# A change to a kernel

A Trainium2 kernel in Tile for eight cores. Each change is traced through the code before it is run; then its result is given, and at the end why.

## The inputs

From the reference program:

~~~python
D_MODEL = 1024
BATCH = 1
SEQ = 512
DEPTH = 1
FOX_HEADS = 8
FOX_HEAD_DIM = D_MODEL // 16
GLA_HEADS = 4
GLA_HEAD_K = D_MODEL // 16
GLA_HEAD_V = D_MODEL // 8
GLA_GATE_RANK = 16
GLA_GATE_TAU = 16.0
GLA_CHUNK = 64
Q_BLOCK = 128
FOX_W = FOX_HEADS * FOX_HEAD_DIM
GLA_KW = GLA_HEADS * GLA_HEAD_K
GLA_VW = GLA_HEADS * GLA_HEAD_V
D_MIX = FOX_W + GLA_VW
IN_SPLITS = (FOX_W, FOX_W, FOX_W, FOX_HEADS, GLA_KW, GLA_KW, GLA_VW, GLA_VW, GLA_GATE_RANK)
D_IN = FOX_W * 3 + FOX_HEADS + GLA_KW * 2 + GLA_VW * 2 + GLA_GATE_RANK
N_MEM = 256
MEM_HEADS = 4
MEM_HEAD_DIM = D_MODEL // MEM_HEADS
D_FF = 2816
MACARON_W = 0.5
RMS_EPS = 1e-6
kernel_name = "fox_gla_hymba_macaron_sandwich_layer"
_drawn_inputs = setup_float32
def setup_float32(seed: int = 0) -> dict:
    key = jax.random.key(0)
    ks = jax.random.split(key, 24)
    L = DEPTH
    return {
        "x": jax.random.normal(ks[0], (BATCH, SEQ, D_MODEL), jnp.float32),
        "mem": jax.random.normal(ks[1], (BATCH, N_MEM, D_MODEL), jnp.float32),
        "ffn1_g_pre": _gain(ks[2], (L, D_MODEL)),
        "ffn1_w_gu": _normal(ks[3], (L, D_MODEL, 2 * D_FF), D_MODEL ** -0.5),
        "ffn1_w_down": _normal(ks[4], (L, D_FF, D_MODEL), D_FF ** -0.5),
        "ffn1_g_post": _gain(ks[5], (L, D_MODEL)),
        "mix_g_pre": _gain(ks[6], (L, D_MODEL)),
        "mix_w_in": _normal(ks[7], (L, D_MODEL, D_IN), D_MODEL ** -0.5),
        "mix_w_a2": _normal(ks[8], (L, GLA_GATE_RANK, GLA_KW), GLA_GATE_RANK ** -0.5),
        "mix_b_a": _normal(ks[9], (L, GLA_KW), 0.1),
        "mix_b_f": _normal(ks[10], (L, FOX_HEADS), 0.1),
        "mix_g_gla": _gain(ks[11], (L, GLA_VW)),
        "mix_w_out": _normal(ks[12], (L, D_MIX, D_MODEL), D_MIX ** -0.5),
        "mix_g_post": _gain(ks[13], (L, D_MODEL)),
        "mem_g_pre": _gain(ks[14], (L, D_MODEL)),
        "mem_g_kv": _gain(ks[15], (L, D_MODEL)),
        "mem_w_q": _normal(ks[16], (L, D_MODEL, D_MODEL), D_MODEL ** -0.5),
        "mem_w_kv": _normal(ks[17], (L, D_MODEL, 2 * D_MODEL), D_MODEL ** -0.5),
        "mem_w_o": _normal(ks[18], (L, D_MODEL, D_MODEL), D_MODEL ** -0.5),
        "mem_g_post": _gain(ks[19], (L, D_MODEL)),
        "ffn2_g_pre": _gain(ks[20], (L, D_MODEL)),
        "ffn2_w_gu": _normal(ks[21], (L, D_MODEL, 2 * D_FF), D_MODEL ** -0.5),
        "ffn2_w_down": _normal(ks[22], (L, D_FF, D_MODEL), D_FF ** -0.5),
        "ffn2_g_post": _gain(ks[23], (L, D_MODEL)),
    }
def setup_float32(seed=0):
    import zlib
    import numpy as np
    out = dict(_drawn_inputs(seed))
    spreads = {}
    factors = {'ffn1_g_pre': 3.118,
     'ffn1_g_post': 4.366,
     'mix_b_a': 2.702,
     'mix_b_f': 4.321,
     'mix_g_gla': 5.984,
     'mix_g_post': 3.968,
     'mem_g_pre': 5.087,
     'mem_g_kv': 3.385,
     'mem_g_post': 17.116,
     'ffn2_g_pre': 31.357,
     'ffn2_g_post': 45.922}
    for name, (base, spread) in spreads.items():
        noise = np.random.default_rng([zlib.crc32(name.encode()), seed]).standard_normal(out[name].shape)
        drawn = base * np.exp(spread * noise) if base else spread * noise
        out[name] = __import__('jax').numpy.asarray(drawn.astype(out[name].dtype))
    for name, factor in factors.items():
        out[name] = (out[name] * factor).astype(out[name].dtype)
    return out
def setup_inputs():
    return {k: jnp.asarray(v).astype(jnp.bfloat16) for k, v in setup_float32(0).items()}
~~~

## The kernel

This version passes the check below. Lines that stand in the diff are not repeated here, as marked.

~~~python
import numpy as np
import ml_dtypes
from concourse import mybir, bass
BF = mybir.dt.bfloat16
F32 = mybir.dt.float32
F16 = mybir.dt.float16
ACT = mybir.ActivationFunctionType
ALU = mybir.AluOpType
EPS = 1e-6
G8 = [list(range(8))]
C4 = ("core_a", "core_b")
C8 = ("core_a", "core_b", "hbm")
def input_shard_spec():
    return {
        "mix_w_a2": (None, None, C4),
        "mix_b_a": (None, C4),
        "mix_b_f": (None, C8),
    }
def consts():
    i = np.arange(128)
# ... lines 21 to 27 stand in the diff
    with (
        tc.sbuf_pool(name="sb", bufs=1) as sb,
        tc.psum_pool(name="ps", bufs=1) as ps,
        tc.manual_schedule(engines={mybir.EngineType.PE, mybir.EngineType.SP, mybir.EngineType.DVE, mybir.EngineType.Activation}),
    ):
        build(tc, nc, ins, outs, sb, ps)
def build(tc, nc, ins, outs, sb, ps):
    V, S, P, T, SP = nc.vector, nc.scalar, nc.gpsimd, nc.tensor, nc.sync
    lo, hi = slice(0, 64), slice(64, 128)
    uid = [0]
    def nm(s):
        uid[0] += 1
        return f"{s}_{uid[0]}"
    def tl(shape, dt, name, tag=None):
        return sb.tile(shape, dt, name=name, tag=tag or name)
    def psb(b, shape=None, dt=F32):
        return ps.tile(shape or [128, 512], dt, name=nm("p"), tag=f"b{b}")
    def after(inst, dep):
        tc.add_manual_dep(inst.ins, dep.ins.name, mybir.DependencyInfo(mybir.DependencyClass.Sync, mybir.DependencyReason.DATA), reason="pace")
    hr = [tl([128, 8, 64], F16, f"hr{t}") for t in range(3)]
    ur = [tl([128, 8, 4, 64], F16, f"ur{j}") for j in range(2)]
    orc = tl([128, 8, 64], F16, "orc")
    kvr = tl([128, 8, 512], F16, "kvr")
    id_np, msk_np, pair_np = consts()
    id_d = nc.inline_tensor(id_np, name="idc")
    msk_d = nc.inline_tensor(msk_np, name="mskc")
    pair_d = nc.inline_tensor(pair_np, name="pairc")
    id16t = tl([128, 128], F16, "id16t")
# ... lines 56 to 63 stand in the diff
    V.memset(warm[:], 0.0)
    def preload(func):
        S.activation(warm[:], warm[:], func)
    zer = tl([128, 512], BF, "zer")
    V.memset(zer[:], 0.0)
    def heat(n, b):
        d = psb(b)
# ... lines 71 to 90 stand in the diff
        for g in range(2):
            for k in range(0, 8, 4):
                SP.dma_start(out=w[:, g, k:k + 4], in_=src[:, g, k:k + 4, bass.ds(pid * 352, 352)])
        return w
    def load_down(name, t):
        src = ins[name][0].rearrange("(R h) n -> h R n", R=8)
        m = 128 if t < 2 else 96
        w = tl([128, 8, 1024], BF, f"{name}{t}", f"dn{t}")
        return w, [
# ... lines 100 to 165 stand in the diff
        sems=14,
    ) as cc:
        sem = iter(cc.sems)
        def send(dst, src, **kw):
# ... lines 170 to 239 stand in the diff
                    out=uT[:, 4 * j:4 * j + 4, :].rearrange("p (c h) t -> p c h t", h=2),
                    in0=pt[:].rearrange("p (c h) t -> p c h t", h=2),
                    in1=gT[:, g:g + 8].rearrange("p (h c) -> p c h", h=2)[:, 2 * j:2 * j + 2, :].unsqueeze(3).broadcast_to([128, 2, 2, 64]),
                    op=ALU.mult,
                )
                if gather is not None:
                    send(gather[j][:].rearrange("p r k t -> p r (k t)"), uT[:, 4 * j:4 * j + 4, :].rearrange("p k t -> p (k t)"), repeat="R p f -> S p R f")
            return h, uT, last
        KS = [0, 4, 1, 5, 2, 6, 3, 7]
        slot = {k: s for s, k in enumerate(KS)}
# ... lines 250 to 290 stand in the diff
        for k in range(0, 8, 4):
            SP.dma_start(out=wgr[:, k:k + 4, :], in_=win_s[:, k:k + 4, 2568:3080])
        wout = tl([128, 8, 1024], BF, "wout", "wo")
        src = ins["mix_w_out"][0].rearrange("(g R p) n -> g p R n", g=2, p=64)
# ... lines 295 to 317 stand in the diff
            for j, k in enumerate(KS):
                T.matmul(pp[:], lhsT=w[:, k, :], rhs=urv(k), start=(j == 0), stop=(j == 7))
        def v_proj(i):
            for j, k in enumerate(KS):
                for b in range(2):
                    T.matmul(pv[b * 64:(b + 1) * 64, i, :], lhsT=ur[slot[k] // 4][:, 2 * i + b, slot[k] % 4, :], rhs=wv[:, k, :], start=(j == 0), stop=(j == 7))
        v_proj(0)
        v_proj(1)
        sp = tl([128, 512], F32, "sp", "ta")
        cs = tl([128, 512], F32, "cs")
        S.activation(sp[:], pz[:], ACT.Softplus, bias=nbfa[:], scale=-1.0)
        preload(ACT.Exp)
        V.tensor_tensor_scan(out=cs[:], data0=reset[:], data1=sp[:], initial=0.0, op0=ALU.mult, op1=ALU.subtract)
        cbc = tl([128, 512], F32, "cbc")
        V.tensor_copy(cbc[lo, :], cs[lo, :])
        P.tensor_copy(cbc[hi, :], cs[lo, :])
        fq = tl([64, 512], F16, "fq")
        fk = tl([64, 512], F16, "fk")
        S.activation(fk[:], pb[lo, :], ACT.Copy)
        eb = tl([128, 512], F32, "eb", "sg")
        enb = tl([128, 512], F32, "enb", "tb")
        S.activation(enb[hi, :], cs[hi, :], ACT.Exp, scale=-1.0 / 16)
        S.activation(eb[hi, :], cs[hi, :], ACT.Exp, scale=1.0 / 16)
        S.activation(fq[:], pa[lo, :], ACT.Copy, scale=-0.125)
        qd = tl([128, 512], F32, "qd")
        kd = tl([128, 512], F32, "kd")
        qh = tl([128, 512], F16, "qh", "hs0")
        ke = tl([128, 512], F16, "ke", "hs2")
        dsc = tl([128, 64, 8], F32, "dsc")
        vv = tl([128, 4, 128], F16, "vv")
        V.tensor_tensor(out=kd[hi, :], in0=pb[hi, :], in1=enb[hi, :], op=ALU.mult)
        V.scalar_tensor_tensor(out=qd[hi, :], in0=pa[hi, :], scalar=0.125, in1=eb[hi, :], op0=ALU.mult, op1=ALU.mult)
        dec = eb[hi, :].rearrange("p (c t) -> p c t", c=8)[:, :, 63:64]
        P.tensor_tensor(out=ke[hi, :].rearrange("p (c t) -> p c t", c=8), in0=kd[hi, :].rearrange("p (c t) -> p c t", c=8), in1=dec.broadcast_to([64, 8, 64]), op=ALU.mult)
        P.tensor_copy(dsc[hi], eb[hi, :].rearrange("p (c t) -> p t c", c=8)[:, 63:64, :].broadcast_to([64, 64, 8]))
        P.memset(dsc[hi, :, 0:1], 0.0)
        P.tensor_copy(qh[hi, :], qd[hi, :])
        scs = []
        for i in range(4):
            n = (i + 1) * 128
            sc = psb([0, 6, 7, 1][i])
# ... lines 359 to 372 stand in the diff
            ss = tl([128, 512], F32, nm("ss"), f"ss{i % 2}")
            mx = tl([128, 1], F32, nm("mx"), f"mx{i}")
            V.tensor_tensor_reduce(out=ss[:, 0:n], in0=scs[i][:, 0:n], in1=cbc[:, 0:n], scale=1.0, scalar=3e38, op0=ALU.add, op1=ALU.min, accum_out=mx[:])
            pr = tl([128, 512], F16, nm("pr"), ["pr0", "pr1", "pr2", "hs1"][i])
            ls = tl([128, 1], F32, nm("ls"), f"ls{i}")
            S.activation(pr[:, 0:n], ss[:, 0:n], ACT.Exp, bias=mx[:], scale=-1.0, accum_out=ls[:])
            prs.append(pr)
            lss.append(ls)
        def recip(i):
            rl = tl([128, 1], F32, nm("rl"), f"rl_{i}")
            V.reciprocal(rl[:], lss[i][:])
            dg = tl([128, 128], F16, nm("dg"), f"dg{i}")
            V.tensor_scalar(out=dg[:], in0=id16, scalar1=rl[:], scalar2=None, op0=ALU.mult)
            dgs.append(dg)
        pts = [None] * 4
        def turn(i):
            pT = psb([2, 6, 7, 1][i])
            for j in range(i + 1):
                T.matmul(pT[:, j * 128:(j + 1) * 128], lhsT=prs[i][:, j * 128:(j + 1) * 128], rhs=dgs[i][:], start=True, stop=True)
            pts[i] = (pT, tl([128, 512], F16, nm("pTs"), ["pTs0", "pTs1", "junk", "junk2"][i]))
# ... lines 393 to 462 stand in the diff
        grf = grp[hi].rearrange("p r t -> p (r t)")
# ... lines 464 to 478 stand in the diff
        T.matmul(pr_[hi].rearrange("p h t -> p (h t)"), lhsT=ones[lo, :], rhs=dh[:].rearrange("p h t -> p (h t)"), start=True, stop=True)
        V.tensor_tensor(
            out=orc[hi].rearrange("p (h j) t -> p h j t", j=2),
            in0=og[hi].rearrange("p (h j) t -> p h j t", j=2),
            in1=pr_[hi].unsqueeze(2).broadcast_to([64, 4, 2, 64]),
            op=ALU.mult,
# ... lines 485 to 520 stand in the diff
            for m in range(4):
                for j, k in enumerate(KS):
                    T.matmul(pq[:, m, :], lhsT=wq_[k // 4][:, k % 4, (hh * 4 + m) * 128:(hh * 4 + m + 1) * 128], rhs=u2T[:, slot[k], :], start=(j == 0), stop=(j == 7))
            V.tensor_scalar(out=qm[:, hh * 4:hh * 4 + 4], in0=pq[:], scalar1=1.0 / 16, scalar2=None, op0=ALU.mult)
        nmx = tl([128, 2], F32, "mem_nmx")
        pe = tl([128, 2, 256], F16, "mem_p", "pr0")
        lm = tl([128, 2], F32, "mem_l")
        rm = tl([128, 2], F32, "mem_r")
        PT = tl([128, 2, 2, 128], F16, "PT", "pr1")
        om = tl([128, 8, 64], F16, "om", "pTs0")
        pSs = []
        for hh in range(2):
            pS = psb(6 + hh, [128, 256])
            pSs.append(pS)
            for k in range(2):
                for par in range(2):
                    R = (hh * 2 + par) * 2 + k
                    T.matmul(pS[par * 64:(par + 1) * 64, :], lhsT=qm[:, R, :], rhs=kvr[:, R, 0:256], start=(k == 0), stop=(k == 1))
        for hh in range(2):
            V.tensor_reduce(out=nmx[:, hh:hh + 1], in_=pSs[hh][:], axis=mybir.AxisListType.X, op=ALU.max, negate=True)
            S.activation(pe[:, hh, :], pSs[hh][:], ACT.Exp, bias=nmx[:, hh:hh + 1], accum_out=lm[:, hh:hh + 1])
        preload(ACT.Silu)
        pPTs = []
        for hh in range(2):
            V.reciprocal(rm[:, hh:hh + 1], lm[:, hh:hh + 1])
            dg = tl([128, 128], F16, nm("dg"), f"dg{hh}")
            V.tensor_scalar(out=dg[:], in0=id16, scalar1=rm[:, hh:hh + 1], scalar2=None, op0=ALU.mult)
            pPT = psb(hh, [128, 2, 128])
            for i in range(2):
                T.matmul(pPT[:, i, :], lhsT=pe[:, hh, i * 128:(i + 1) * 128], rhs=dg[:], start=True, stop=True)
            (V.tensor_copy if hh == 0 else S.copy)(PT[:, hh], pPT[:])
        for hh in range(2):
            pO = psb(4 + hh, [128, 4, 64])
            for rr in range(4):
                R = hh * 4 + rr
# ... lines 556 to 567 stand in the diff
            if i == 0:
# ... lines 569 to 580 stand in the diff
            V.scalar_tensor_tensor(out=y[:, c * 256:c * 256 + 256], in0=fg[:, c * 256:c * 256 + 256], scalar=r[:], in1=h3[:, c * 256:c * 256 + 256], op0=ALU.mult, op1=ALU.add)
            send(ur[c][:].rearrange("p r k t -> p r (k t)"), y[:, c * 256:c * 256 + 256].bitcast(F16), repeat="R p f -> S p R f")
        for c in range(2):
            for h in range(2):
                (SP if h == 0 else S).dma_start(out=ov[h, c], in_=ur[c][h * 64:(h + 1) * 64].rearrange("p r k t -> p r (k t)").bitcast(BF))
~~~

## The check

Each version is built for the chip and then run in the instruction-level simulator with its race detector on. The run must end, and the outputs must be finite and agree with the reference within bounds. A version can fail by a data race, a semaphore race, a deadlock, NaN or inf, wrong values, a read of memory that it has not written, or a refusal by the build. The simulator fills memory that was never written with NaN and refuses most reads of bytes that still belong to an earlier tile. Tile gives a tile its slot at its first write; tiles of one tag take their slots in the order in which the code first writes them, while other ready work may be reordered; a deadlock over slots is found when the kernel is built.

## Change 1, to the kernel above

~~~diff
--- before.py
+++ after.py
@@ -21,7 +21,7 @@
     cmask = np.where(i[None, :] > i[:, None], 1e30, 0.0).astype(ml_dtypes.bfloat16)
     same = (i[:, None] // 64) == (i[None, :] // 64)
     gmask = np.where(same & (i[:, None] <= i[None, :]), 1.0, 0.0).astype(ml_dtypes.bfloat16)
-    pair = ((i[:, None] % 64) == (i[None, :] % 64)).astype(np.float32)
+    pair = ((i[:, None] % 64) == (i[None, :] % 64)).astype(np.float32) / 1024.0
     return np.eye(128).astype(np.float16), np.concatenate([cmask, gmask], axis=1), pair
 def kernel(tc, ins, outs):
     nc = tc.nc
@@ -56,8 +56,6 @@
     msk = tl([128, 256], BF, "msk")
     pairt = tl([128, 128], F32, "pairt")
     id16, cmask, gmask, pair = id16t[:], msk[:, 0:128], msk[:, 128:256], pairt[:]
-    epst = tl([128, 1], F32, "epst")
-    V.memset(epst[:], EPS)
     mhalf = tl([128, 256], F32, "mhalf")
     V.memset(mhalf[:], -0.5)
     warm = tl([128, 1], F32, "warm")
@@ -71,20 +69,27 @@
         for _ in range(n):
             T.matmul(d[:], lhsT=zer[:, 0:128], rhs=zer[:], start=True, stop=True)
     heat(14, 6)
+    onesr = tl([1, 128], F32, "onesr")
+    P.memset(onesr[:], 1.0)
+    epsr = tl([1, 8], F32, "epsr")
+    P.memset(epsr[:], 0.0)
+    P.memset(epsr[:, 0:1], EPS)
+    P.memset(epsr[:, 3:4], EPS)
+    P.memset(epsr[:, 4:5], EPS / 1024)
+    P.memset(epsr[:, 7:8], EPS)
     preload(ACT.Silu)
     x_d = ins["x"][0]
     xt = [tl([128, 1024], BF, f"xt{i}", ["ss0", "ss1", "ptmp", "ta"][i]) for i in range(4)]
     for i in range(4):
         SP.dma_start(out=xt[i][:], in_=x_d[i * 128:(i + 1) * 128, :])
     pid = SP.partition_id()
+    g1row = tl([8, 128], BF, "g1row")
+    S.dma_start(out=g1row[:], in_=ins["ffn1_g_pre"][0].rearrange("(k p) -> k p", p=128))
     S.dma_start(out=id16t[:], in_=id_d[:])
-    gain_rows = tl([56, 128], BF, "gain_rows")
-    V.memset(gain_rows[32:56, :], 0.0)
-    gnames = ["ffn1_g_pre", "mix_g_pre", "mem_g_pre", "mem_g_kv", "ffn2_g_pre"]
-    for j, n in enumerate(gnames):
-        S.dma_start(out=gain_rows[j * 8:(j + 1) * 8, :], in_=ins[n][0].rearrange("(k p) -> k p", p=128))
-    S.dma_start(out=gain_rows[40:48, 64:128], in_=ins["mix_g_gla"][0].rearrange("(k p) -> k p", p=64))
-    gi = {"ffn1": 0, "mix": 8, "mem": 16, "kv": 24, "ffn2": 32, "gla": 40}
+    gnames = ["mix_g_pre", "mem_g_pre", "mem_g_kv", "ffn2_g_pre"]
+    gi = {"mix": 0, "mem": 8, "kv": 16, "ffn2": 24, "gla": 32}
+    gain_rows = tl([40, 128], BF, "gain_rows")
+    V.memset(gain_rows[32:40, :], 0.0)
     def load_gu(name):
         w = tl([128, 2, 8, 352], BF, name, "gu")
         src = ins[name][0].rearrange("(k p) (g n) -> p g k n", p=128, g=2)
@@ -100,66 +105,111 @@
             (lambda r=r: SP.dma_start(out=w[0:m, r:r + 4, :], in_=src[t * 128:t * 128 + m, r:r + 4, :]))
             for r in (0, 4)
         ]
-    gu1 = load_gu("ffn1_w_gu")
-    dn1, dn1_go = zip(*(load_down("ffn1_w_down", t) for t in range(3)))
-    dn1_go[0][0]()
-    dn1_go[0][1]()
     def load_gain_bc(name, tag):
         g = tl([128, 512], BF, name, tag)
         for h in range(2):
             SP.dma_start(out=g[h * 64:(h + 1) * 64, :], in_=ins[name][0:1, h * 512:(h + 1) * 512].broadcast_to([64, 512]))
         return g
+    gu1 = load_gu("ffn1_w_gu")
+    xown = tl([128, 512], BF, "xown")
+    for h in range(2):
+        SP.dma_start(out=xown[h * 64:(h + 1) * 64, :], in_=x_d[bass.ds(pid * 64, 64), h * 512:(h + 1) * 512])
+    win_s = ins["mix_w_in"][0].rearrange("(k p) n -> p k n", p=128)
+    wa = tl([128, 8, 128], BF, "wa")
+    wb = tl([128, 8, 128], BF, "wb")
+    wv = tl([128, 8, 128], BF, "wv")
+    wz = tl([128, 8, 1], BF, "wz")
+    wga = tl([128, 8, 16], BF, "wga")
+    wd = tl([128, 8, 128], BF, "wd")
+    wa2 = tl([16, 64], BF, "wa2")
+    bfa = tl([128, 1], BF, "bfa")
+    head = pid // 2
+    SP.dma_start(out=wz[:], in_=win_s[:, :, bass.ds(pid + 1536, 1)])
+    SP.dma_start(out=pairt[:], in_=pair_d[:])
+    gp_ffn1 = load_gain_bc("ffn1_g_post", "gpa")
+    for j, n in enumerate(gnames):
+        S.dma_start(out=gain_rows[j * 8:(j + 1) * 8, :], in_=ins[n][0].rearrange("(k p) -> k p", p=128))
+    S.dma_start(out=gain_rows[32:40, 64:128], in_=ins["mix_g_gla"][0].rearrange("(k p) -> k p", p=64))
+    S.dma_start(out=wa2[:], in_=ins["mix_w_a2"][0])
+    S.dma_start(out=bfa[lo, :], in_=ins["mix_b_f"][0:1, 0:1].broadcast_to([64, 1]))
+    S.dma_start(out=bfa[hi, :], in_=ins["mix_b_a"][0].rearrange("(p o) -> p o", o=1))
+    S.dma_start(out=wga[:], in_=win_s[:, :, 3080:3096])
+    dn1, dn1_go = zip(*(load_down("ffn1_w_down", t) for t in range(3)))
+    dn1_go[0][0]()
+    dn1_go[0][1]()
+    dn1_go[1][0]()
     ones = tl([128, 64], F16, "ones")
     P.memset(ones[:], 1.0)
+    at = tl([128, 4, 128], F16, "at")
+    P.memset(at[:], 0.0)
     vz = tl([128, 4, 2, 64], F16, "vz")
     P.memset(vz[:], 0.0)
     reset = tl([128, 512], F32, "reset")
     P.memset(reset[:], 1.0)
     P.memset(reset[hi, :].rearrange("p (c t) -> p c t", c=8)[:, :, 0:1], 0.0)
-    gps = psb(7, [128, 56])
-    T.matmul(gps[:], lhsT=gain_rows[:], rhs=id16[0:56, 0:56], start=True, stop=True)
-    gT = tl([128, 56], F32, "gT")
-    V.tensor_copy(gT[:], gps[:])
-    def rsqrt(ssq, scale, eps, parts=slice(0, 128), w=1):
-        v = tl([128, w], F32, nm("rv"), f"rv{w}")
-        r = tl([128, w], F32, nm("rr"), f"rr{w}")
+    def gains(rows, n, name, b):
+        gps = psb(b, [128, n])
+        T.matmul(gps[:], lhsT=rows[:], rhs=id16[0:n, 0:n], start=True, stop=True)
+        g = tl([128, n], F32, name)
+        V.tensor_copy(g[:], gps[:])
+        return g
+    def rsqrt(ssq, scale, eps, parts=slice(0, 128), w=1, tag=""):
+        v = tl([128, w], F32, nm("rv"), f"rv{w}{tag}")
+        r = tl([128, w], F32, nm("rr"), f"rr{w}{tag}")
         V.tensor_scalar(out=v[parts, :], in0=ssq, scalar1=scale, scalar2=eps, op0=ALU.mult, op1=ALU.add)
         P.tensor_tensor(out=r[parts, :], in0=v[parts, :], in1=mhalf[parts, 0:w], op=ALU.pow)
         return r
-    def norm_T(ts, g, dst, banks, stats):
-        ssq = tl([128, 2], F32, nm("ssq"), stats)
+    def norm_T(ts, g, dst, banks, name):
+        ssq = tl([128, 2], F32, nm("ssq"), name)
         for i, t in enumerate(ts):
-            sq = tl([128, 1024], BF, nm("sq"), ["gate", "dsc"][i])
+            sq = tl([128, 1024], BF, nm("sq"), ["qd", "kd"][i])
             if i == 0:
                 S.activation(sq[:], t[:], ACT.Square, accum_out=ssq[:, 0:1])
             else:
                 V.tensor_tensor_reduce(out=sq[:], in0=t[:], in1=t[:], scale=1.0, scalar=0.0, op0=ALU.mult, op1=ALU.add, accum_out=ssq[:, 1:2])
         yield
-        r = rsqrt(ssq[:], 1.0 / 1024, EPS, w=2)
+        r = rsqrt(ssq[:], 1.0 / 1024, EPS, w=2, tag=name)
+        yield
         drs = []
         for i in range(2):
             dr = tl([128, 128], F16, nm("dr"), f"dr{i}")
             V.tensor_scalar(out=dr[:], in0=id16, scalar1=r[:, i:i + 1], scalar2=None, op0=ALU.mult)
             drs.append(dr)
+        yield
+        pts = [psb(banks[b], [128, 2, 256]) for b in range(4)]
         for b in range(4):
-            pt = psb(banks[b], [128, 2, 256])
             for kk in range(2):
                 k = b * 2 + kk
                 for i in range(2):
-                    T.matmul(pt[:, kk, i * 128:(i + 1) * 128], lhsT=ts[i][:, k * 128:(k + 1) * 128], rhs=drs[i][:], start=True, stop=True)
+                    T.matmul(pts[b][:, kk, i * 128:(i + 1) * 128], lhsT=ts[i][:, k * 128:(k + 1) * 128], rhs=drs[i][:], start=True, stop=True)
+        yield
+        for b in range(4):
             if b % 2 == 0:
-                V.tensor_tensor(out=dst[:, b * 2:b * 2 + 2, :], in0=pt[:], in1=gT[:, g + b * 2:g + b * 2 + 2].unsqueeze(2).broadcast_to([128, 2, 256]), op=ALU.mult)
+                V.tensor_tensor(out=dst[:, b * 2:b * 2 + 2, :], in0=pts[b][:], in1=g[:, b * 2:b * 2 + 2].unsqueeze(2).broadcast_to([128, 2, 256]), op=ALU.mult)
             else:
                 for kk in range(2):
                     k = b * 2 + kk
-                    S.activation(dst[:, k, :], pt[:, kk, :], ACT.Copy, scale=gT[:, g + k:g + k + 1])
+                    S.activation(dst[:, k, :], pts[b][:, kk, :], ACT.Copy, scale=g[:, k:k + 1])
         yield
     xT = tl([128, 8, 512], F16, "xT", "wqa")
-    xn = [norm_T(xt[2 * i:2 * i + 2], gi["ffn1"], xT[:, :, i * 256:(i + 1) * 256], range(4 * i, 4 * i + 4), f"xssq{i}") for i in range(2)]
-    next(xn[0])
-    next(xn[0])
-    next(xn[1])
-    next(xn[1])
+    g1T = None
+    xns = []
+    for i in range(2):
+        xns.append(lambda i=i: norm_T(xt[2 * i:2 * i + 2], g1T, xT[:, :, i * 256:(i + 1) * 256], range(4 * i, 4 * i + 4), f"xssq{i}"))
+    xn = []
+    a = None
+    g1T = gains(g1row, 8, "g1T", 7)
+    a, b = xns[0](), xns[1]()
+    next(a)
+    next(a)
+    next(b)
+    next(a)
+    next(b)
+    next(a)
+    next(a)
+    next(b)
+    next(b)
+    next(b)
     with tc.collective(
         replica_groups=G8,
         shared_outs=[t[:] for t in hr] + [u[:] for u in ur] + [orc[:], kvr[:]],
@@ -170,70 +220,81 @@
             s = next(sem)
             inc = cc.remote_dma_broadcast_einops(dst, src, remote_sem=s, **kw)
             cc.wait_inc(s, inc, acquire=[dst])
-        def ffn_gu(gu, rhs_of, ks, paced, split):
+        def ffn_gu(gu, rhs_of, ks, paced, split, extra={}):
             for t in range(3):
                 m = 128 if t < 2 else 96
                 pgu = [psb(2 * t), psb(2 * t + 1)]
                 for cols in ([slice(0, 256), slice(256, 512)] if split and t == 0 else [slice(0, 512)]):
                     for g in range(2):
                         for j, k in enumerate(ks):
-                            mm = T.matmul(pgu[g][0:m, cols], lhsT=gu[:, g, k, t * 128:t * 128 + m], rhs=rhs_of(k, cols), start=(j == 0), stop=(j == 7))
-                for go in paced[t]:
-                    after(go(), mm)
+                            T.matmul(pgu[g][0:m, cols], lhsT=gu[:, g, k, t * 128:t * 128 + m], rhs=rhs_of(k, cols), start=(j == 0), stop=(j == 7))
                 sg = tl([128, 512], F32, nm("sg"), "sg")
                 hs = tl([128, 8, 64], F16, nm("hs"), f"hs{t}")
                 S.activation(sg[0:m, :], pgu[0][0:m, :], ACT.Silu)
-                V.scalar_tensor_tensor(out=hs[0:m].rearrange("p s k -> p (s k)"), in0=pgu[1][0:m, :], scalar=1.0 / 64, in1=sg[0:m, :], op0=ALU.mult, op1=ALU.mult)
+                hw = V.scalar_tensor_tensor(out=hs[0:m].rearrange("p s k -> p (s k)"), in0=pgu[1][0:m, :], scalar=1.0 / 64, in1=sg[0:m, :], op0=ALU.mult, op1=ALU.mult)
                 send(hr[t][0:m], hs[0:m], rearrange="R p S k -> S p R k")
+                for go in paced[t]:
+                    after(go(), hw)
+                if t in extra:
+                    extra[t]()
+        def own_mm(halves, lhsT, rhs, first, last):
+            for c in range(2):
+                for h in range(2):
+                    T.matmul(halves[c][h * 64:(h + 1) * 64, :], lhsT=lhsT, rhs=rhs[:, h * 512 + c * 256:h * 512 + c * 256 + 256], start=first, stop=last)
         def ffn_down(dn):
-            out_ps = psb(6)
+            f = [psb(6, [128, 256]), psb(7, [128, 256])]
             n = 0
             for t in range(3):
                 m = 128 if t < 2 else 96
                 for r in range(8):
-                    for h in range(2):
-                        T.matmul(out_ps[h * 64:(h + 1) * 64, :], lhsT=hr[t][0:m, r, :], rhs=dn[t][0:m, r, h * 512:(h + 1) * 512], start=(n == 0), stop=(n == 23))
+                    own_mm(f, hr[t][0:m, r, :], dn[t][0:m, r, :], n == 0, n == 23)
                     n += 1
-            return out_ps
+            return f
         def res_ssq(st, res):
             junk = tl([128, 512], BF, nm("junk"), "junk")
             S.activation(junk[:], res[:], ACT.Square, accum_out=st[:, 3:4])
         def stats(n):
-            return tl([128, 4], F32, f"st{n}")
-        def gained(f_ps, gpost):
+            return tl([128, 5], F32, f"st{n}")
+        def sums(f, res, st, gpost, ff, b, full=True):
+            tot = psb(b, [128, 4])
+            T.matmul(tot[:], lhsT=onesr[:], rhs=epsr[:, 4:8] if ff else epsr[:, 0:4], start=True, stop=False)
             fg = tl([128, 512], F32, nm("fg"), "ptmp")
-            V.tensor_tensor(out=fg[:], in0=f_ps[:], in1=gpost[:], op=ALU.mult)
-            return fg
-        def sq_of_f(st, f_ps):
-            junk = tl([128, 512], BF, nm("junk"), "junk")
-            S.activation(junk[:], f_ps[:], ACT.Square, accum_out=st[:, 0:1])
-        def r_of(tot, ff):
-            return rsqrt(tot, 4.0 / 1024, EPS / 1024) if ff else rsqrt(tot, 1.0 / 1024, EPS)
-        def post_pre(f_ps, res, st, gpost, ff, tag, g, gather=None):
-            sq_of_f(st, f_ps)
-            fg = gained(f_ps, gpost)
-            junk = tl([128, 512], BF, nm("junk"), "junk")
-            S.activation(junk[:], fg[:], ACT.Square, accum_out=st[:, 1:2])
-            junk2 = tl([128, 512], BF, nm("junk"), "junk2")
-            V.tensor_tensor_reduce(out=junk2[:], in0=fg[:], in1=res[:], scale=2.0, scalar=0.0, op0=ALU.mult, op1=ALU.add, accum_out=st[:, 2:3])
-            tot = psb(7, [128, 4])
-            T.matmul(tot[:], lhsT=pair, rhs=st[:], start=True, stop=True)
+            for c in range(2):
+                junk = tl([128, 512], BF, nm("junk"), "junk")
+                S.activation(junk[:, 0:256], f[c][:], ACT.Square, scale=2.0 if ff else 1.0, accum_out=st[:, 4 * c:4 * c + 1])
+                o = slice(256 - c * 256, 512 - c * 256)
+                V.tensor_tensor(out=fg[:, o], in0=f[1 - c][:], in1=gpost[:, o], op=ALU.mult)
+            if full:
+                junk = tl([128, 512], BF, nm("junk"), "junk")
+                S.activation(junk[:], fg[:], ACT.Square, accum_out=st[:, 1:2])
+                junk2 = tl([128, 512], BF, nm("junk"), "junk2")
+                V.tensor_tensor_reduce(out=junk2[:], in0=fg[:], in1=res[:], scale=2.0, scalar=0.0, op0=ALU.mult, op1=ALU.add, accum_out=st[:, 2:3])
+            T.matmul(tot[:, 0:1], lhsT=pair, rhs=st[:, 4:5], start=False, stop=False)
+            n = 4 if full else 1
+            T.matmul(tot[:, 0:n], lhsT=pair, rhs=st[:, 0:n], start=False, stop=True)
             tots = tl([128, 4], F32, nm("tots"), "tots")
-            V.tensor_copy(tots[:], tot[:])
-            r = r_of(tots[:, 0:1], ff)
+            V.tensor_copy(tots[:, 0:n], tot[:, 0:n])
+            r = tl([128, 1], F32, nm("r1"), "r1")
+            P.tensor_tensor(out=r[:], in0=tots[:, 0:1], in1=mhalf[:, 0:1], op=ALU.pow)
+            return fg, tots, r
+        def post_pre(f, res, st, gpost, ff, tag, g, banks, gather=None, fill=None):
+            fg, tots, r = sums(f, res, st, gpost, ff, banks[0])
             q1 = tl([128, 1], F32, nm("q1"), "q1")
             q2 = tl([128, 1], F32, nm("q2"), "q2")
-            V.scalar_tensor_tensor(out=q1[:], in0=tots[:, 1:2], scalar=r[:], in1=tots[:, 2:3], op0=ALU.mult, op1=ALU.add)
-            V.scalar_tensor_tensor(out=q2[:], in0=q1[:], scalar=r[:], in1=tots[:, 3:4], op0=ALU.mult, op1=ALU.add)
-            r2 = rsqrt(q2[:], 1.0 / 1024, EPS)
+            r2 = tl([128, 1], F32, nm("r2"), "r2")
+            P.tensor_scalar(out=q1[:], in0=tots[:, 1:2], scalar1=r[:], scalar2=tots[:, 2:3], op0=ALU.mult, op1=ALU.add)
+            P.tensor_scalar(out=q2[:], in0=q1[:], scalar1=r[:], scalar2=tots[:, 3:4], op0=ALU.mult, op1=ALU.add)
+            P.tensor_tensor(out=r2[:], in0=q2[:], in1=mhalf[:, 0:1], op=ALU.pow)
             h = tl([128, 512], F16, nm("h"), tag)
             V.scalar_tensor_tensor(out=h[:], in0=fg[:], scalar=r[:], in1=res[:], op0=ALU.mult, op1=ALU.add)
             dr = tl([128, 128], F16, nm("dr"), "dr0")
             V.tensor_scalar(out=dr[:], in0=id16, scalar1=r2[:], scalar2=None, op0=ALU.mult)
+            if fill is not None:
+                fill()
             uT = tl([128, 8, 64], F16, nm("uT"), "uT")
             last = None
             for j in range(2):
-                pt = psb(j, [128, 4, 64])
+                pt = psb(banks[1 + j], [128, 4, 64])
                 for c in range(2):
                     T.matmul(pt[:, 2 * c:2 * c + 2, :].rearrange("p h t -> p (h t)"), lhsT=h[:, (2 * j + c) * 128:(2 * j + c + 1) * 128], rhs=dr[:], start=True, stop=True)
                 last = V.tensor_tensor(
@@ -250,41 +311,41 @@
         def urv(k, cols=None):
             s = slot[k]
             return ur[s // 4][:, :, s % 4, :]
-        ffn_gu(gu1, lambda k, cols: xT[:, k, cols], range(8), [[dn1_go[1][0]], [dn1_go[1][1], dn1_go[2][0]], [dn1_go[2][1]]], True)
-        xown = tl([128, 512], BF, "xown")
-        SP.dma_start(out=pairt[:], in_=pair_d[:])
-        for h in range(2):
-            SP.dma_start(out=xown[h * 64:(h + 1) * 64, :], in_=x_d[bass.ds(pid * 64, 64), h * 512:(h + 1) * 512])
-        gp_ffn1 = load_gain_bc("ffn1_g_post", "gpa")
-        win_s = ins["mix_w_in"][0].rearrange("(k p) n -> p k n", p=128)
-        wa = tl([128, 8, 128], BF, "wa")
-        wb = tl([128, 8, 128], BF, "wb")
-        wv = tl([128, 8, 128], BF, "wv")
-        wz = tl([128, 8, 1], BF, "wz")
-        wga = tl([128, 8, 16], BF, "wga")
-        wd = tl([128, 8, 128], BF, "wd")
-        wa2 = tl([16, 64], BF, "wa2")
-        bfa = tl([128, 1], BF, "bfa")
-        head = pid // 2
-        SP.dma_start(out=wga[:], in_=win_s[:, :, 3080:3096])
-        SP.dma_start(out=wz[:], in_=win_s[:, :, bass.ds(pid + 1536, 1)])
-        SP.dma_start(out=wa2[:], in_=ins["mix_w_a2"][0])
-        SP.dma_start(out=bfa[lo, :], in_=ins["mix_b_f"][0:1, 0:1].broadcast_to([64, 1]))
-        SP.dma_start(out=bfa[hi, :], in_=ins["mix_b_a"][0].rearrange("(p o) -> p o", o=1))
+        wgaT = tl([16, 8, 128], BF, "wgaT", "tb")
+        nbfa = tl([128, 1], F32, "nbfa")
+        st1 = stats(1)
+        def fold_a():
+            for j in range(2):
+                gtp = psb(6 + j, [16, 4, 128])
+                for k in range(4):
+                    T.matmul(gtp[:, k, :], lhsT=wga[:, 4 * j + k, :], rhs=id16, start=True, stop=True)
+                if j == 0:
+                    V.tensor_copy(wgaT[:, 0:4, :], gtp[:])
+                else:
+                    S.copy(wgaT[:, 4:8, :], gtp[:])
+        def fold_b():
+            gep = psb(0, [128, 8, 64])
+            for k in range(8):
+                T.matmul(gep[:, k, :], lhsT=wgaT[:, k, :], rhs=wa2[:], start=True, stop=True)
+            V.tensor_copy(wd[:, :, 64:128], gep[:])
+            V.tensor_copy(wd[:, :, 0:64], wz[:].broadcast_to([128, 8, 64]))
+            V.tensor_scalar(out=nbfa[:], in0=bfa[:], scalar1=-1.0, scalar2=None, op0=ALU.mult)
+            res_ssq(st1, xown)
+        gT = gains(gain_rows, 40, "gT", 5)
+        ffn_gu(gu1, lambda k, cols: xT[:, k, cols], range(8), [[dn1_go[1][1]], [dn1_go[2][0]], [dn1_go[2][1]]], True, {0: fold_a, 1: fold_b})
         for dst, off in (
             (wa[:, :, 0:64], pid * 64), (wa[:, :, 64:128], head * 64 + 1544),
             (wb[:, :, 0:64], pid * 64 + 512), (wb[:, :, 64:128], head * 64 + 1800),
             (wv[:, :, 0:64], pid * 64 + 1024), (wv[:, :, 64:128], pid * 64 + 2056),
         ):
             SP.dma_start(out=dst, in_=win_s[:, :, bass.ds(off, 64)])
-        st1 = stats(1)
-        res_ssq(st1, xown)
+        f1 = ffn_down(dn1)
+        heat(4, 3)
+        h1, u1T, sent1 = post_pre(f1, xown, st1, gp_ffn1, True, "h1", gi["mix"], [0, 1, 2], ur, lambda: heat(9, 3))
         preload(ACT.Softplus)
-        f1 = ffn_down(dn1)
-        h1, u1T, sent1 = post_pre(f1, xown, st1, gp_ffn1, True, "h1", gi["mix"], ur)
-        heat(6, 5)
+        heat(12, 3)
         wgr = tl([128, 8, 512], BF, "wgr", "wqb")
-        mt_ = [tl([128, 1024], BF, f"mt{i}", ["cs", "cbc"][i]) for i in range(2)]
+        mt_ = [tl([128, 1024], BF, f"mt{i}", ["mt0", "mt1"][i]) for i in range(2)]
         wkv = tl([128, 8, 256], BF, "wkv")
         wkv_s = ins["mem_w_kv"][0].rearrange("(k p) (g n) -> p k g n", p=128, g=2)
         after(SP.dma_start(out=msk[:], in_=msk_d[:]), sent1)
@@ -295,23 +356,15 @@
         for r in range(0, 8, 4):
             for g in range(2):
                 SP.dma_start(out=wout[g * 64:(g + 1) * 64, r:r + 4, :], in_=src[g, :, r:r + 4, :])
-        wgaT = tl([16, 8, 128], BF, "wgaT", "tb")
-        for j in range(2):
-            gtp = psb(2 + j, [16, 4, 128])
-            for k in range(4):
-                T.matmul(gtp[:, k, :], lhsT=wga[:, 4 * j + k, :], rhs=id16, start=True, stop=True)
-            if j == 0:
-                V.tensor_copy(wgaT[:, 0:4, :], gtp[:])
-            else:
-                S.copy(wgaT[:, 4:8, :], gtp[:])
-        gep = psb(4, [128, 8, 64])
-        for k in range(8):
-            T.matmul(gep[:, k, :], lhsT=wgaT[:, k, :], rhs=wa2[:], start=True, stop=True)
-        V.tensor_copy(wd[:, :, 64:128], gep[:])
-        V.tensor_copy(wd[:, :, 0:64], wz[:].broadcast_to([128, 8, 64]))
-        nbfa = tl([128, 1], F32, "nbfa")
-        V.tensor_scalar(out=nbfa[:], in0=bfa[:], scalar1=-1.0, scalar2=None, op0=ALU.mult)
-        heat(4, 5)
+        for i in range(2):
+            SP.dma_start(out=mt_[i][:], in_=ins["mem"][0, i * 128:(i + 1) * 128, :])
+        for g in range(2):
+            SP.dma_start(out=wkv[:, :, g * 128:(g + 1) * 128], in_=wkv_s[:, :, g, bass.ds(pid * 128, 128)])
+        gp_mix = load_gain_bc("mix_g_post", "gpb")
+        wq_ = [tl([128, 4, 1024], BF, f"wq{i}", ["wqa", "wqb"][i]) for i in range(2)]
+        wq_s = ins["mem_w_q"][0].rearrange("(k p) n -> p k n", p=128)
+        for k in range(0, 4, 2):
+            SP.dma_start(out=wq_[0][:, k:k + 2, :], in_=wq_s[:, k:k + 2, :])
         pz, pa, pb = psb(1), psb(2), psb(3)
         pv = psb(4, [128, 4, 128])
         for w, pp in ((wd, pz), (wb, pb), (wa, pa)):
@@ -359,14 +412,16 @@
             scs.append(sc)
             T.matmul(sc[:, 0:n], lhsT=fq[:, i * 128:n], rhs=fk[:, 0:n], start=True, stop=False)
             T.matmul(sc[:, i * 128:n], lhsT=id16, rhs=cmask, start=False, stop=True)
-        pat = psb(5)
-        for i in range(4):
-            T.matmul(pat[:, i * 128:(i + 1) * 128], lhsT=kd[hi, i * 128:(i + 1) * 128], rhs=qd[hi, i * 128:(i + 1) * 128], start=True, stop=True)
         v_proj(2)
         v_proj(3)
         pkt = psb(3, [128, 4, 64], F16)
         for i in range(4):
             T.transpose(pkt[:, i, :], ke[hi, i * 128:(i + 1) * 128], id16[hi, hi])
+        pat = psb(5, [128, 4, 64])
+        for i in range(4):
+            for b in range(2):
+                c = slice((2 * i + b) * 64, (2 * i + b) * 64 + 64)
+                T.matmul(pat[b * 64:(b + 1) * 64, i, :], lhsT=kd[hi, c], rhs=qd[hi, c], start=True, stop=True)
         prs, dgs, lss = [], [], []
         def softmax(i):
             n = (i + 1) * 128
@@ -393,70 +448,55 @@
         def turned(i):
             pT, o = pts[i]
             n = (i + 1) * 128
-            (V.tensor_copy if i % 2 == 0 else S.copy)(o[:, 0:n], pT[:, 0:n])
-        at = tl([128, 4, 128], F16, "at", "kvs")
+            S.copy(o[:, 0:n], pT[:, 0:n])
         ken = tl([128, 4, 64], F16, "ken")
         softmax(0)
         softmax(1)
+        S.copy(vv[:], pv[:])
         softmax(2)
         recip(0)
-        S.copy(vv[:, 0:2], pv[:, 0:2])
+        V.tensor_copy(ken[:], pkt[:])
+        for b in range(2):
+            V.tensor_copy(vz[b * 64:(b + 1) * 64, :, b, :], vv[b * 64:(b + 1) * 64, :, 64:128])
         softmax(3)
         recip(1)
-        S.copy(vv[:, 2:4], pv[:, 2:4])
-        V.tensor_tensor(out=at[:], in0=pat[:].rearrange("p (i t) -> p i t", i=4), in1=gmask.unsqueeze(1).broadcast_to([128, 4, 128]), op=ALU.mult)
-        V.tensor_copy(ken[:], pkt[:])
+        turn(0)
+        psc = psb(0, [128, 64, 8])
+        for i in range(4):
+            T.matmul(psc[hi, :, 2 * i:2 * i + 2].rearrange("p v b -> p b v"), lhsT=ken[:, i, :], rhs=vz[:, i, :, :], start=True, stop=True)
+        turn(1)
+        turned(0)
         recip(2)
         for b in range(2):
-            P.tensor_copy(vz[b * 64:(b + 1) * 64, :, b, :], vv[b * 64:(b + 1) * 64, :, 64:128])
-        turn(0)
-        turn(1)
-        turned(0)
+            V.tensor_tensor(out=at[b * 64:(b + 1) * 64, :, b * 64:(b + 1) * 64], in0=pat[b * 64:(b + 1) * 64], in1=gmask[b * 64:(b + 1) * 64, b * 64:(b + 1) * 64].unsqueeze(1).broadcast_to([64, 4, 64]), op=ALU.mult)
         turned(1)
         recip(3)
         turn(2)
+        turn(3)
         turned(2)
-        psc = psb(0, [128, 64, 8])
-        for i in range(4):
-            T.matmul(psc[hi, :, 2 * i:2 * i + 2].rearrange("p v b -> p b v"), lhsT=ken[:, i, :], rhs=vz[:, i, :, :], start=True, stop=True)
         stt = tl([128, 64, 8], F16, "stt")
         V.tensor_tensor_scan(out=stt[hi].rearrange("p v c -> p (v c)"), data0=dsc[hi].rearrange("p v c -> p (v c)"), data1=psc[hi].rearrange("p v c -> p (v c)"), initial=0.0, op0=ALU.mult, op1=ALU.add)
-        turn(3)
         turned(3)
         pxo = psb(4)
         def fox_pv(i):
             n = (i + 1) * 128
             for j in range(i + 1):
                 T.matmul(pxo[lo, i * 128:n], lhsT=vv[:, j, 0:64], rhs=pts[i][1][:, j * 128:(j + 1) * 128], start=(j == 0), stop=(j == i))
+        grp = psb(5, [128, 8, 64])
+        for r in range(8):
+            for j, k in enumerate(KS):
+                T.matmul(grp[hi, r, :], lhsT=wgr[:, k, r * 64:(r + 1) * 64], rhs=u1T[:, slot[k], :], start=(j == 0), stop=(j == 7))
         oT = tl([128, 512], F16, "oT")
         fox_pv(0)
         fox_pv(1)
         fox_pv(2)
         fox_pv(3)
-        pgo = psb(5)
+        pgo = psb(7)
         for i in range(4):
             T.matmul(pgo[hi, i * 128:(i + 1) * 128], lhsT=vv[:, i, 64:128], rhs=at[:, i, :], start=True, stop=False)
             for c in (2 * i, 2 * i + 1):
                 if c:
                     T.matmul(pgo[hi, c * 64:(c + 1) * 64], lhsT=stt[hi, :, c - 1], rhs=qh[hi, c * 64:(c + 1) * 64], start=False, stop=(c % 2 == 1))
-        S.copy(oT[lo, :], pxo[lo, :])
-        osent = V.tensor_copy(oT[hi, :], pgo[hi, :])
-        send(orc[:], oT[:].rearrange("p (s k) -> p s k", s=8), rearrange="R p S k -> S p R k")
-        for i in range(2):
-            ld = SP.dma_start(out=mt_[i][:], in_=ins["mem"][0, i * 128:(i + 1) * 128, :])
-            if i == 0:
-                after(ld, osent)
-        for g in range(2):
-            SP.dma_start(out=wkv[:, :, g * 128:(g + 1) * 128], in_=wkv_s[:, :, g, bass.ds(pid * 128, 128)])
-        gp_mix = load_gain_bc("mix_g_post", "gpb")
-        wq_ = [tl([128, 4, 1024], BF, f"wq{i}", ["wqa", "wqb"][i]) for i in range(2)]
-        wq_s = ins["mem_w_q"][0].rearrange("(k p) n -> p k n", p=128)
-        for k in range(0, 8, 2):
-            SP.dma_start(out=wq_[k // 4][:, k % 4:k % 4 + 2, :], in_=wq_s[:, k:k + 2, :])
-        grp = psb(1, [128, 8, 64])
-        for r in range(8):
-            for j, k in enumerate(KS):
-                T.matmul(grp[hi, r, :], lhsT=wgr[:, k, r * 64:(r + 1) * 64], rhs=u1T[:, slot[k], :], start=(j == 0), stop=(j == 7))
         g1 = tl([128, 512], F32, "g1", "ta")
         g2 = tl([128, 512], F32, "g2", "tb")
         gate = tl([128, 8, 64], F32, "gate")
@@ -464,15 +504,28 @@
         S.activation(g1[hi, :], grf, ACT.Tanh, scale=0.5)
         V.scalar_tensor_tensor(out=g2[hi, :], in0=g1[hi, :], scalar=1.0, in1=grf, op0=ALU.add, op1=ALU.mult)
         P.tensor_tensor(out=gate[hi], in0=g2[hi, :].rearrange("p (r t) -> p r t", r=8), in1=gT[hi, gi["gla"]:gi["gla"] + 8].unsqueeze(2).broadcast_to([64, 8, 64]), op=ALU.mult)
+        S.copy(oT[lo, :], pxo[lo, :])
+        osent = V.tensor_copy(oT[hi, :], pgo[hi, :])
+        send(orc[:], oT[:].rearrange("p (s k) -> p s k", s=8), rearrange="R p S k -> S p R k")
+        for k in range(4, 8, 2):
+            ld = SP.dma_start(out=wq_[1][:, k - 4:k - 2, :], in_=wq_s[:, k:k + 2, :])
+            if k == 4:
+                after(ld, osent)
+        memT = tl([128, 8, 256], F16, "memT")
+        mn = norm_T(mt_, gT[:, gi["kv"]:gi["kv"] + 8], memT, [0, 1, 2, 4], "mssq")
+        next(mn)
+        next(mn)
         osq = tl([128, 8, 64], F16, "osq", "fq")
         S.activation(osq[hi], orc[hi], ACT.Square)
-        pn = psb(2, [64, 4])
+        pn = psb(5, [64, 4])
         for h in range(4):
             for j in range(2):
                 T.matmul(pn[:, h:h + 1], lhsT=osq[hi, 2 * h + j, :], rhs=ones[hi, 0:1], start=(j == 0), stop=(j == 1))
-        rg = rsqrt(pn[:], 4.0 / 128, 4.0 * EPS, parts=lo, w=4)
         og = tl([128, 8, 64], F32, "og", "ta")
         V.tensor_tensor(out=og[hi], in0=orc[hi], in1=gate[hi], op=ALU.mult)
+        rg = rsqrt(pn[:], 4.0 / 128, 4.0 * EPS, parts=lo, w=4)
+        next(mn)
+        next(mn)
         dh = tl([64, 4, 64], F16, "dh")
         V.tensor_tensor(out=dh[:], in0=id16[lo, 0:64].unsqueeze(1).broadcast_to([64, 4, 64]), in1=rg[lo, :].unsqueeze(2).broadcast_to([64, 4, 64]), op=ALU.mult)
         pr_ = psb(6, [128, 4, 64])
@@ -485,36 +538,38 @@
         )
         st2 = stats(2)
         res_ssq(st2, h1)
-        mp = psb(3)
+        next(mn)
+        mp = [psb(3, [128, 256]), psb(7, [128, 256])]
         for r in range(8):
-            for h in range(2):
-                T.matmul(mp[h * 64:(h + 1) * 64, :], lhsT=orc[:, r, :], rhs=wout[:, r, h * 512:(h + 1) * 512], start=(r == 0), stop=(r == 7))
+            own_mm(mp, orc[:, r, :], wout[:, r, :], r == 0, r == 7)
+        kvp = psb(5)
+        for k in range(8):
+            T.matmul(kvp[:, 0:256], lhsT=wkv[:, k, 0:128], rhs=memT[:, k, :], start=(k == 0), stop=(k == 7))
+        for i in range(2):
+            for k in range(8):
+                T.matmul(kvp[:, 256 + i * 128:384 + i * 128], lhsT=memT[:, k, i * 128:(i + 1) * 128], rhs=wkv[:, k, 128:256], start=(k == 0), stop=(k == 7))
+        kvs = tl([128, 512], F16, "kvs")
+        st3 = stats(3)
         wo = tl([128, 8, 1024], BF, "wo", "wo")
         wo_s = ins["mem_w_o"][0].rearrange("(k p) n -> p k n", p=128)
-        for k in range(0, 8, 2):
-            SP.dma_start(out=wo[:, k:k + 2, :], in_=wo_s[:, k:k + 2, :])
+        kv_inst = []
+        def kv_out():
+            kv_inst.append(S.copy(kvs[:], kvp[:]))
+            heat(6, 4)
+        def load_wo(ks):
+            return [SP.dma_start(out=wo[:, k:k + 2, :], in_=wo_s[:, k:k + 2, :]) for k in ks]
+        load_wo([0, 2])
+        h2, u2T, _ = post_pre(mp, h1, st2, gp_mix, False, "h2", gi["mem"], [0, 1, 2], None, kv_out)
+        send(kvr[:], kvs[:], repeat="R p f -> S p R f")
+        res_ssq(st3, h2)
+        rest = load_wo([4, 6])
+        after(rest[0], kv_inst[0])
         gp_mem = load_gain_bc("mem_g_post", "gpa")
         gu2 = load_gu("ffn2_w_gu")
         gp_ffn2 = load_gain_bc("ffn2_g_post", "gpb")
         dn2, dn2_go = zip(*(load_down("ffn2_w_down", t) for t in range(3)))
         for go in dn2_go[0]:
             go()
-        memT = tl([128, 8, 256], F16, "memT")
-        mn = norm_T(mt_, gi["kv"], memT, [2, 4, 5, 6], "mssq")
-        next(mn)
-        next(mn)
-        h2, u2T, _ = post_pre(mp, h1, st2, gp_mix, False, "h2", gi["mem"])
-        kvp = psb(2)
-        for k in range(8):
-            T.matmul(kvp[:, 0:256], lhsT=wkv[:, k, 0:128], rhs=memT[:, k, :], start=(k == 0), stop=(k == 7))
-        for i in range(2):
-            for k in range(8):
-                T.matmul(kvp[:, 256 + i * 128:384 + i * 128], lhsT=memT[:, k, i * 128:(i + 1) * 128], rhs=wkv[:, k, 128:256], start=(k == 0), stop=(k == 7))
-        kvs = tl([128, 512], F16, "kvs")
-        S.copy(kvs[:], kvp[:])
-        send(kvr[:], kvs[:], repeat="R p f -> S p R f")
-        st3 = stats(3)
-        res_ssq(st3, h2)
         qm = tl([128, 8, 64], F16, "qm", "pTs1")
         for hh in range(2):
             pq = psb(4 + hh, [128, 4, 64])
@@ -556,12 +611,12 @@
                 for i in range(2):
                     T.matmul(pO[:, rr, :], lhsT=kvr[:, R, 256 + i * 128:384 + i * 128], rhs=PT[:, hh, i, (rr // 2) * 64:(rr // 2) * 64 + 64], start=(i == 0), stop=(i == 1))
             (V.tensor_copy if hh == 0 else S.copy)(om[:, hh * 4:hh * 4 + 4], pO[:])
-        cp = psb(3)
+        cp = [psb(3, [128, 256]), psb(2, [128, 256])]
         for k in range(8):
-            for h in range(2):
-                T.matmul(cp[h * 64:(h + 1) * 64, :], lhsT=om[:, k, :], rhs=wo[:, k, h * 512:(h + 1) * 512], start=(k == 0), stop=(k == 7))
-        h3, u3T, sent3 = post_pre(cp, h2, st3, gp_mem, False, "h1", gi["ffn2"], ur)
-        heat(8, 5)
+            own_mm(cp, om[:, k, :], wo[:, k, :], k == 0, k == 7)
+        heat(4, 4)
+        h3, u3T, sent3 = post_pre(cp, h2, st3, gp_mem, False, "h1", gi["ffn2"], [0, 1, 6], ur, lambda: heat(9, 4))
+        heat(12, 4)
         rest = dn2_go[1] + dn2_go[2]
         for i, go in enumerate(rest[:2]):
             ld = go()
@@ -569,12 +624,8 @@
                 after(ld, sent3)
         ffn_gu(gu2, urv, KS, [[rest[2]], [rest[3]], []], False)
         f2 = ffn_down(dn2)
-        st4 = stats(4)
-        sq_of_f(st4, f2)
-        fg = gained(f2, gp_ffn2)
-        tot = psb(7, [128, 1])
-        T.matmul(tot[:], lhsT=pair, rhs=st4[:, 0:1], start=True, stop=True)
-        r = r_of(tot[:], True)
+        heat(4, 3)
+        fg, _, r = sums(f2, None, stats(4), gp_ffn2, True, 0, full=False)
         ov = outs[0][0].rearrange("(r t) (h c n) -> h c t r n", r=8, h=2, c=2)
         y = tl([128, 512], BF, "y")
         for c in range(2):
~~~

### Trace

1. Hunks in order.
 - `pair` is divided by 1024; `epst` goes.
 - `onesr`, `epsr`, `g1row` arrive; `gain_rows` is 40 rows with new `gi` offsets.
 - Loads of `xown`, `wz`, `wga` and others move up; `at` is zeroed early under its own tag.
 - `norm_T` has five yields, sq tags `qd`/`kd`, and four banks at once.
 - `ffn_gu` paces on `hw` and runs `extra`; `own_mm` splits outputs over two banks.
 - `sums` builds `tot` in PSUM with the epsilon folded in; `post_pre` takes banks and `fill`.
 - `fold_a`/`fold_b` use banks 6, 7, 0; `gT` uses bank 5.
 - `mt_`, `wkv`, `gp_mix`, `wq_[0]` load early; `mt_` gets tags `mt0`/`mt1`.
 - `pat` is two 64-row blocks; `grp` goes to bank 5, `pgo` to 7, `mn` to 0, 1, 2, 4.
 - `mp` uses 3/7, `kvp` 5, `cp` 3/2; the tail calls `sums(..., full=False)`.

2. Are the new constants equivalent? The old ff value was `4.0 / 1024` times the sum plus `EPS / 1024`. Now the square uses `scale=2.0`, giving 4f², `pair` divides by 1024, and `epsr[:, 4:5]` adds EPS/1024. The other case takes `epsr[:, 0:1]` = EPS with scale 1. Columns 3 and 7 add EPS to the residual mean, so `q2` = r(r·t1+t2)+t3 is already mean plus EPS, and `r2` is its power −0.5. Columns 1 and 2 get zero. The values agree.

3. Does `tot` accumulate properly? `T.matmul(tot[:], lhsT=onesr[:], ...start=True` writes four columns on 128 partitions with K=1. It sets the bits there, and the Trainium skill's PSUM page says a later matmul without the first flag adds where the bit is set. `st[:, 4:5]` then adds to column 0, and `st[:, 0:n]` adds to 0:n. No other matmul touches that bank between them. Every start flag in `own_mm` lies in another bank.

4. Is every `st` column written? For c=0 the accumulator goes to column 0, for c=1 to column 4. Column 1 comes from the `fg` square, 2 from the reduce, 3 from `res_ssq` (`st1` in `fold_b`, `st2` before `mp`, `st3` before it is used). With `full=False`, n=1, so only columns 0 and 4 are read and only `tot[:, 0:1]` is copied. No unwritten column is read.

5. `own_mm`: c=0,h=0 takes rhs 0:256 into `f[0][0:64]`; c=0,h=1 takes 512:768 into `f[0][64:128]`; c=1,h=1 takes 768:1024 into `f[1]`. Its four first flags hit four disjoint bank and quadrant sets. In `sums`, c=0 fills `fg[:, 256:512]` from `f[1]`, and c=1 fills 0:256 from `f[0]`, with matching `gpost` columns.

6. Generators, first trip: a gets next numbers 1, 2, 4, 6, 7 and b gets 3, 5, 8, 9, 10, five each. Thus a's drs are read by a's matmuls before b rewrites `dr0`/`dr1`. `rsqrt` has tags `rv2xssq0` and `rv2xssq1`, so the interleaving shares no `rsqrt` slot. `g1T` is bound before `xns[0]()` runs. The `mn` run: squares, rsqrt; then drs, matmuls after `rg`; then evacuation before `mp`. That is five as well.

7. Gains: `gains(gain_rows, 40, "gT", 5)` transposes 40 rows. Rows 32:40 are cleared by `V.memset`, then columns 64:128 are loaded, so `gT[hi, 32:40]` holds the gla gains. Rows 0:32 come from four loads of eight, matching offsets 0, 8, 16, 24. The call stands before every use of `gT`.

8. Could `wd` be read unfilled? `fold_a` reads `wga`, loaded earlier, and fills both `wgaT` halves. `fold_b` writes columns 64:128 and 0:64 of `wd`, and `nbfa`. Both run in `extra`, before the projections. Bank 0 for `gep` held t=0's gate output, read by the Silu; banks 6 and 7 held b's norm tiles, already evacuated in code order.

9. Does the at change lose the mask? `gmask` is zero outside the two 64-blocks, and those blocks of `at` are zeroed by `P.memset(at[:], 0.0)`. The pat product for b, i uses columns (2i+b)·64 of both `kd` and `qd`, output at partitions b·64, which is the diagonal block. The multiply has one PSUM input. `at` is therefore the same matrix. The Trainium skill states no bar on an fp32 product with a 64-column tile.

10. Slot and queue cycles in attention. Vector order: softmax 0, 1, 2, recip 0, `ken`, `vz`, softmax 3, recip 1, 2, `at`, recip 3, scan. Scalar order: exp 0, exp 1, `vv`, exp 2, exp 3, then turned. `vz` needs `vv`, which needs only `pv`. PE turn(0) needs recip 0; `psc` needs `vz` and bank 0 freed by softmax 0; turn(1) bank 6, turn(2) bank 7, turn(3) bank 1 need softmaxes already issued. `grp` on bank 5 needs only `at`. `pgo` on bank 7 needs `turned(2)`, which needs turn(2), earlier on PE. No edge points forward.

11. SP order: the paced loads wait for `hw`, whose inputs `gu1` and x were issued earlier. `wq_[0]` takes `wqa` after `xT`'s readers. `wq_[1]` shares `wqb` with `wgr`; its first DMA is issued after the `grp` matmuls in code. `wo` follows `mp`, the last reader of `wout`. `rest[0]` waits for the `kvs` copy, whose inputs `wkv` and `memT` need no later SP load. This closes without a cycle.

12. Remote traffic: sends are 3 + 2 + 1 + 1 + 2 + 3 + 2 = 14 against `sems=14`. Is a peer's second `ur` write late enough? It needs this core's `orc`, sent after `pgo`, which sits after every projection and v_proj on the in-order PE. The second `hr` writes come later still, behind the second `ur` gather, so `ffn_down(dn1)` has finished.

13. Later banks: `pn` 5 follows `grp`, whose tanh and `g2` reads precede; `kvp` 5 follows `pn`'s `rsqrt` read. Banks 0, 1, 2, 4 are evacuated by the last `next(mn)` before `post_pre` and `heat(6, 4)`. `cp` 2 follows u2T's evacuation; bank 6 for `pt` follows `pS`, and `f2` on 6 follows that.

14. Space: new slots are mainly mt0/mt1 4096 bytes, `at` or `kvs` 1024, `onesr` 512, `g1row` 256. Printed tags sum to roughly 196,000 bytes against about 212,992, so the gap exceeds 5 KiB.

15. Pool additions `P.tensor_scalar` and the pow read SBUF only: `tots`, `r`, `q1`, `q2`, `mhalf`, each on its own partitions. A Pool core therefore reads what it wrote itself, and the Pool pairs over `r`, `q1` and `q2`, like the `tots` copy and the `mhalf` memset, are edges that Tile orders.

16. Nothing traced fails. The riskiest new access is the three-part accumulation into `tot`; the first matmul's `start=True` over all four columns closes it. The fp32 `pat` blocks are the next doubt. The forecast is a pass.

Verdict before the run: it passes the check (chance of passing: 80 in 100).

### Result

The version passed the check.

## Why change 1 passed

A near version deadlocked:

~~~text
concourse.bass_interp.DeadlockException: Deadlock detected!
Tile sq_110_935 (needed by I-936, InstActivation from kernel.py::167) is waiting for a slot of tag 'gate' of pool 'sb' (bufs=1); all of that tag's slots are held by gate_923.
Tile wo_1059 (needed by I-1060, InstDMACopy from kernel.py::560) is waiting for a slot of tag 'wo' (without tag= or offset=, a tile's tag is its name) of pool 'sb' (bufs=1); all of that tag's slots are held by wout_594.
If the tiles on a line above must be live at the same time, raise bufs= for their tag or give some of them another tag.
[cut]
~~~

From that version to this one:

~~~diff
--- before.py
+++ after.py
@@ -163,5 +163,5 @@
         ssq = tl([128, 2], F32, nm("ssq"), name)
         for i, t in enumerate(ts):
-            sq = tl([128, 1024], BF, nm("sq"), ["gate", "dsc"][i])
+            sq = tl([128, 1024], BF, nm("sq"), ["qd", "kd"][i])
             if i == 0:
                 S.activation(sq[:], t[:], ACT.Square, accum_out=ssq[:, 0:1])
~~~

The weakest place is the memory norm, moved up by change 1: `next(mn)` twice now stands before `V.tensor_tensor(out=og[hi], in0=orc[hi], in1=gate[hi], op=ALU.mult)`. Its Square takes a scratch slot in `sq = tl([128, 1024], BF, nm("sq"), ["qd", "kd"][i])`. That line keeps it right: the last readers of `qd` and `kd` (the `pat` matmuls, the `qh` copy, the `ke` product) stand before `mn` and need nothing from it.

With `["gate", "dsc"][i]` the first Square on ScalarE needs the slot of `gate`, still unread by `og`. VectorE keeps its written order under `tc.manual_schedule`. The norm's `rsqrt` there reads both columns of `ssq`, so it waits for that Square, and `og` stands behind it. `gate` is never released. The message says this: `sq_110_935` waits for tag `gate`, held by `gate_923`. The `wo_1059` line is a consequence: `wout` is released by the `mp` matmuls, which come after `og`.

The message shows the single slot of a bufs=1 tag held by `gate_923`; that the slot comes free only after every reader of the tile is Tile's release rule, which the message does not spell out. The kernel before the change also used `gate` and `dsc`, but protected itself by running `mn` after `og` and `mp`. The build finds the cycle, so the near version gives no program. A chip run of this version: not run.

The trace in hindsight. The forecast was right, but no step closed the deciding risk. Step 1 lists "sq tags `qd`/`kd`" and later steps never follow those slots: step 6 checks `rv2xssq0`, `dr0`, `dr1` and the order of the calls, step 13 the banks, and step 11's "This closes without a cycle" follows SP loads without the scratch tiles behind `memT`. That conclusion holds here only because `qd` and `kd` are free by then. The counts hold: five yields, calls 1, 2, 4, 6, 7 and 3, 5, 8, 9, 10, and 3 + 2 + 1 + 1 + 2 + 3 + 2 = 14 sends. Step 14's "roughly 196,000" is given without addends, so it is an estimate; the build settles that the space suffices, and that the `pat` matmuls of step 9 are accepted.

To carry over. When a block with scratch tiles moves up in a manually scheduled kernel, look at the tags it borrows: with `bufs=1`, a reader of the slot's previous tile must not stand, on an engine that keeps its written order, behind an instruction that waits for the block's write of that slot.
